# A change to a kernel

A Trainium2 kernel in raw Bass. Each change is traced through the code before it is run; then its result is given, and at the end why.

## The inputs

From the reference program:

~~~python
D_MODEL = 1024
BATCH = 1
SEQ = 256
DEPTH = 2
N_MIXERS = 2
N_META = 16
GDN_HEADS = 8
GDN_HEAD_DIM = 128
GDN_WIDTH = GDN_HEADS * GDN_HEAD_DIM
GDN_CONV = 4
CHUNK = 64
META_PAD = (-N_META) % CHUNK
SC_WIDTH = D_MODEL
SC_CONV = 3
D_FF = 2816
FFN_CONV = 3
N_LAYERS_A = (DEPTH + 1) // 2
N_LAYERS_B = DEPTH // 2
ALPHA = (2.0 * DEPTH) ** 0.25
BETA_INIT = (8.0 * DEPTH) ** -0.25
LN_EPS = 1e-5
RMS_EPS = 1e-6
L2_EPS = 1e-6
Q_BLOCK = 128
P_DIM = 256
MLA_HEADS = 8
MLA_NOPE = 64
MLA_ROPE = 32
MLA_V = 64
Q_LORA = 256
KV_LORA = 256
ROPE_BASE = 10000.0
SB_HEADS = 8
SB_DIM = 64
FOX_HEADS = 16
FOX_DIM = 64
D_FF_2 = ((-(-8 * D_MODEL // 3)) + 255) // 256 * 256
DEEPNORM_ALPHA = (2.0 * DEPTH) ** 0.25
DEEPNORM_BETA = (8.0 * DEPTH) ** -0.25
N_EVEN = (DEPTH + 1) // 2
N_ODD = DEPTH // 2
IN_A = Q_LORA + KV_LORA + MLA_ROPE
IN_B = 3 * SB_HEADS * SB_DIM
IN_C = 3 * FOX_HEADS * FOX_DIM + FOX_HEADS
MIX_A = MLA_HEADS * MLA_V + SB_HEADS * SB_DIM
def setup_inputs(seed=0):
    out = dict(first_inputs(seed))
    for name, value in second_inputs(seed + 1).items():
        if name != "x":
            out[name + "_2"] = value
    return out
def setup_inputs(seed=0):
    import zlib
    import numpy as np
    out = dict(_drawn_inputs(seed))
    spreads = {}
    factors = {'a_norm': 8.0, 'a_q_norm_2': 8.0, 'a_kv_norm_2': 8.0, 'ple_b_gate_2': 8.0}
    for name, (base, spread) in spreads.items():
        noise = np.random.default_rng([zlib.crc32(name.encode()), seed]).standard_normal(out[name].shape)
        drawn = base * np.exp(spread * noise) if base else spread * noise
        out[name] = __import__('jax').numpy.asarray(drawn.astype(out[name].dtype))
    for name, factor in factors.items():
        out[name] = (out[name] * factor).astype(out[name].dtype)
    return out
~~~

## The kernel

This version passes the check below. Parts that the changes do not touch are left out, as marked.

~~~python
from contextlib import ExitStack
import numpy as np
import concourse.bass as bass
from concourse import mybir
F32 = mybir.dt.float32
F32R = mybir.dt.float32r
ALU = mybir.AluOpType
ACT = mybir.ActivationFunctionType
AX = mybir.AxisListType.X
P = 128
D = 1024
KT = D // P
SEQ, META = 256, 16
L = SEQ + META
FF = 2816
FT = FF // P
HEADS_A = 8
CH = 128
PROB = 17
SUB = 16
ALPHA = 4.0 ** 0.25
RING = 4
# ... lines 23 to 28 left out
U = {}
NU = 0
for _n, _c in _SIZES:
    U[_n] = NU
# ... lines 33 to 57 left out
ROW_BASE = {}
# ... lines 59 to 69 left out
LAST_ORDER = [_last_order(n) for n in range(8)]
# ... lines 71 to 78 left out
def _bank_uses():
    names = ["gates", "decay1", "decay2", "decay3", "decay4", "mean", "ss_k", "rk"]
# ... lines 81 to 92 stand in the diff
SUB_BANKS = [(0, 1, 14), (2, 3, 10), (4, 5, 6), (7, 8, 9, 11, 12, 13)]
SUB_PLACE = {_j: (_b, PROB * sum(SUB - 1 - _i for _i in _js[:_n])) for _b, _js in enumerate(SUB_BANKS) for _n, _j in enumerate(_js)}
GROUPS = [slice(0, 6), slice(6, 12), slice(12, PROB)]
CHUNK = [slice(0, META), slice(META, META + CH), slice(META + CH, L)]
Q_PART = [slice(0, META + CH), slice(META + CH, L)]
PART = [slice(0, N_MIX - CH), slice(N_MIX - CH, N_MIX)]
def conv_unit(j):
    return U["kq"] + j if j < 12 else U["qv"] + j - 12
# ... lines 101 to 104 left out
def build(nc, w, h0, par, ca, cb, cs, pin, out):
    with ExitStack() as ctx:
        sems = {}
        def S(name):
            if name not in sems:
                sems[name] = ctx.enter_context(nc.semaphore(name))
            return sems[name]
        def sb(name, shape, dt=F32, where=ctx):
            return where.enter_context(nc.sbuf_tensor(name, shape, dt))
        raw = sb("raw", [P, RING, D])
        w_hi = sb("w_hi", [P, RING, D], F32R)
# ... lines 116 to 119 left out
        x_hi = sb("x_hi", [P, KT, L], F32R)
        x_lo = sb("x_lo", [P, KT, L], F32R)
# ... lines 122 to 125 left out
        negmean = sb("negmean", [P, RING])
# ... lines 127 to 134 left out
        bank = [ctx.enter_context(nc.psum_tensor(f"bank{i}", [P, 512], F32)) for i in range(8)]
        acc, misc = bank[:4], bank[4:]
# ... lines 137 to 148 left out
        with ExitStack() as gdn:
            con_g = sb("con_g", [P, NCA - 2 * P], where=gdn)
            kqv = sb("kqv", [P, 24, L], where=gdn)
# ... lines 152 to 158 left out
            packed = sb("packed", [P, 2, P], where=gdn)
# ... lines 160 to 170 left out
            col = sb("col", [P, 9, PROB], where=gdn)
            e_last = sb("e_last", [P, 8], where=gdn)
            masks = sb("masks", [P, 3, P], F32R, where=gdn)
# ... lines 174 to 180 stand in the diff
        av = sb("av", [P, 2, N_MIX])
# ... lines 182 to 187 left out
        probT = sb("probT", [P, 2, 384])
# ... lines 189 to 217 left out
        with ExitStack() as fox:
# ... lines 219 to 221 left out
            dn = sb("dn", [P, SEQ], F32R, where=fox)
            yp_hi = sb("yp_hi", [P, KT, SEQ], F32R, where=fox)
            yp_lo = sb("yp_lo", [P, KT, SEQ], F32R, where=fox)
            v_f = sq[:, :, :].rearrange("p a n -> p (a n)")[:, 0:2048].rearrange("p (i g n) -> p i g n", i=2, g=2)
# ... lines 226 to 235 left out
        def v_banks(g):
            first = U["f_v"] + 2 * g
            return [acc[first % RING], acc[(first + 1) % RING]]
# ... lines 239 to 250 left out
        def was_read(eng, name):
            b, n = BANK_USE[name]
            eng.wait_ge(S(f"misc{b}_free"), n + 1)
# ... lines 254 to 257 left out
        def one_head(base, hd, sign=0):
# ... lines 259 to 297 left out
        def _(pe):
# ... lines 299 to 306 left out
            def panels(u0, n, N, x_set=None, x=(x_hi, x_lo)):
                def body(u, s, j, x_before=None):
                    slot = s % RING
                    start_unit(u, s)
                    for k in range(KT):
                        if x_before is not None:
                            pe.wait_ge(S("x_ready"), x_before + k + 1)
                        c = slice(k * P, k * P + P)
                        mm = three(acc[slot][:, 0:N], w_hi[:, slot, c], w_lo[:, slot, c], x[0][:, k, 0:N],
                                   x[1][:, k, 0:N], k == 0, k == KT - 1)
                    mm.then_inc(S("unit_done"), 1)
# ... lines 318 to 324 stand in the diff
                    for q, u in enumerate((u0, u0 + 1)):
                        if i == 0:
                            pe.wait_ge(S("lo_ready"), u + 1)
                            pe.wait_ge(S("acc_used"), released + q if released < u0 else u0)
                            pe.wait_ge(S("x_hi"), hi + 1)
                        elif q == 0:
                            pe.wait_ge(S("x_hi"), hi + i + 1)
                        o = acc[u % RING][:, 0:N]
                        mm = pe.matmul(o, w_hi[:, u % RING, c], x[0][:, k, 0:N], start=(i == 0), stop=False)
                        if i == q == 0 and owed[0]:
# ... lines 335 to 340 stand in the diff
                    for u in (u0, u0 + 1):
                        mm = pe.matmul(acc[u % RING][:, 0:N], w_hi[:, u % RING, c], x[1][:, k, 0:N], start=False, stop=(i == KT - 1))
                        if i == KT - 1:
                            mm.then_inc(S("unit_done"), 1)
            def pair_by_tile(u0, N, x_set, x):
                for k in range(KT):
                    pe.wait_ge(S("x_ready"), X_LO_BEFORE[x_set] + k + 1)
                    c = slice(k * P, k * P + P)
                    for u in (u0, u0 + 1):
# ... lines 350 to 352 left out
                        if k == KT - 1:
                            mm.then_inc(S("unit_done"), 1)
# ... lines 355 to 358 left out
            def variance(n, N):
                pe.wait_ge(S("sq_sum"), n + 1)
                pe.matmul(misc[0][:, 0:N], C("ones"), hs[:, 0:N], start=True, stop=True).then_inc(S("ln_var"), 1)
# ... lines 362 to 492 left out
            def decayed_q(b):
                o = take(f"qg{b}")
                for i in range(2):
                    mm = pe.matmul(o[:, 256 * i:256 * i + 256], one_head(64, 2 * b - 2 + i), two_parts(1, 64)[:, META:L], start=True, stop=True)
                mm.then_inc(filled(f"qg{b}"), 1)
# ... lines 498 to 575 left out
            pe.wait_ge(S("own_set"), 1)
            pe.wait_ge(S("sub_in"), 16)
# ... lines 578 to 586 stand in the diff
                    first_product(lv, g)
# ... lines 588 to 590 left out
                if lv == 4:
                    pe.wait_ge(S("kqv_silu"), 12)
                    grams(1, 0, 8, "kq1")
                    grams(2, 0, 8, "kq2")
                elif lv == 5:
                    pe.wait_ge(S("kqv_silu"), 16)
# ... lines 597 to 601 left out
            pe.wait_ge(S("packed"), 2)
# ... lines 603 to 607 left out
            pe.matmul(o[:, 0:P], Y[:, 0, :], v_beta[:, 0, :], start=True, stop=True).then_inc(filled("vn0"), 1)
            decayed_q(2)
            turned("kt2", [kqv[:, hd, CHUNK[1]] for hd in heads_of(1)])
            for c in range(2):
                turned(f"vt{c + 1}", [kqv[:, 16 + hd, CHUNK[c + 1]] for hd in heads_of(0)])
            pe.wait_ge(S("v_spread"), 1)
            was_read(pe, "kt0")
            for i in range(2):
                o = take(f"s1.{i}")
# ... lines 617 to 632 stand in the diff
                was_read(pe, f"vn1.{i}")
                o = take(f"s2.{i}")
                for hd in heads_of(i):
                    mm = pe.matmul(o[:, quarter(hd)], k_dec[:, 1 + hd, :], v_new[:, hd, :], start=True, stop=True)
                mm.then_inc(filled(f"s2.{i}"), 1)
# ... lines 638 to 738 left out
            def softmax_heads(n, base, scores, v):
                def score(hd):
                    if base + hd >= 2:
                        pe.wait_ge(S("sm_max"), base + hd - 1)
                    scores(hd).then_inc(S("sm_scores"), 1)
                def turn(hd):
                    g = base + hd
                    pe.wait_ge(S("sm_probs"), g + 1)
                    if g >= 2:
                        pe.wait_ge(S("sm_turned_copied"), g - 1)
                    o = misc[2 + hd % 2]
                    for j in range(3):
                        mm = pe.transpose(o[:, j * P:j * P + P], prob[:, g % 2, j * P:j * P + P], C("ident"))
                    mm.then_inc(S("sm_turned"), 1)
                def times_v(hd):
                    g = base + hd
# ... lines 755 to 762 stand in the diff
                    pe.matmul(ob[rows, 0:256], v(0, hd), pT[:, 0:256], start=True, stop=False)
                    pe.matmul(ob[rows, 128:256], v(1, hd), pT[:, 256:384], start=False, stop=True).then_inc(S("pv_done"), 1)
# ... lines 765 to 772 left out
            def mla_scores(hd):
                pe.wait_ge(S("sm_max"), hd) if hd else pe.wait_ge(S("acc_used"), U["m_out"])
                scores_mla(hd).then_inc(S("sm_scores"), 1)
            def mla_turn(hd):
                pe.wait_ge(S("sm_probs"), hd + 1)
                if hd:
                    pe.wait_ge(S("sm_turned_copied"), hd)
                for j in range(3):
                    mm = pe.transpose(misc[3][:, j * P:j * P + P], prob[:, hd % 2, j * P:j * P + P], C("ident"))
                mm.then_inc(S("sm_turned"), 1)
# ... lines 783 to 836 left out
            def ffn_and_ple(i, n, up, dn, proj, gate):
# ... lines 838 to 840 left out
                pe.wait_ge(S("acc_used"), dn + 2)
# ... lines 842 to 849 stand in the diff
            pair_by_tile(U["f_f"], SEQ, "ple", (yp_hi, yp_lo))
# ... lines 851 to 853 left out
            pe.wait_ge(S("acc_used"), U["f_v"] - 2)
            tokens(U["f_v"], KT, yp_hi, yp_lo, v_banks(0))
            pe.wait_ge(S("dn_ready"), 1)
            pe.wait_ge(S("sel_set"), 1)
            pe.wait_ge(S("acc_used"), U["f_v"])
# ... lines 859 to 867 left out
        def _(act):
# ... lines 869 to 873 left out
            def row_mean(u, s):
                if s in ROW_BASE:
                    slot = loaded(u, s)
                    if ROW_BASE[s]:
                        act.wait_ge(S("w_mean"), u + (ROW_BASE[s] - s))
                    A(unused[:, :], raw[:, slot, :], ACT.Identity, scale=-1.0 / D, accum_out=negmean[:, slot:slot + 1]).then_inc(S("w_mean"), 1)
            def split(u, s):
                if s >= NU:
                    return
                slot = loaded(u, s)
                if s >= RING:
                    act.wait_ge(S("unit_done"), u - (RING - 1))
                if s in ROW_BASE:
                    act.wait_ge(S("w_mean"), u + (ROW_BASE[s] - s + 1))
                    A(w_hi[:, slot, :], raw[:, slot, :], ACT.Identity, bias=negmean[:, slot:slot + 1]).then_inc(S("hi_ready"), 1)
                else:
                    A(w_hi[:, slot, :], raw[:, slot, :], ACT.Copy).then_inc(S("hi_ready"), 1)
            def ahead(u, s):
                split(u + RING, s + RING)
                row_mean(u + (RING + 1), s + RING + 1)
# ... lines 894 to 951 left out
            act.wait_ge(S("unit_done"), 1)
# ... lines 953 to 964 left out
            def first_tap(j):
                u = conv_unit(j)
                act.wait_ge(S("unit_done"), u + 1)
                if j >= 2:
                    act.wait_ge(S("kqv_silu"), j - 1)
                A(conv_a[:, j % 2, :], acc[u % RING][:, 0:L], ACT.Copy, scale=one_of(j * 4 + 3, "a_conv")).then_inc(S("tap0"), 1)
                if j < 23:
# ... lines 972 to 981 stand in the diff
            def conv_units(j0, n):
# ... lines 983 to 986 left out
            act.dma_start(T[:, 0:SUB - 1, :], cs).then_inc(S("sub_in"), 16)
# ... lines 988 to 1016 left out
            def z_unit(u, i):
                act.wait_ge(S("unit_done"), u + 1)
# ... lines 1019 to 1028 left out
            def scaled(name, dst, kind, which):
                o = bank_of(act, name)
                for i, (j, p) in enumerate(which):
                    a = A(dst[:, j, :], o[:, P * i:P * i + P], ACT.Copy, scale=col[:, kind, p:p + 1])
# ... lines 1033 to 1038 stand in the diff
            scaled("vt0", v_beta, K_NORM, [(0, 0)])
            o = bank_of(act, "vn0")
            A(v_new0, o[:, 0:P], ACT.Copy).then_inc(freed("vn0"), 1)
            keys(1)
            o = bank_of(act, "s1.0")
            A(state1[:, 0:4, :], o[:, :].rearrange("p (a n) -> p a n", a=4), ACT.Copy).then_inc(freed("s1.0"), 1)
            o = bank_of(act, "o0")
# ... lines 1046 to 1051 stand in the diff
            def new_values(c):
                for i in range(2):
# ... lines 1054 to 1061 left out
            for i in range(2):
                o = bank_of(act, f"o1.{i}")[:, :].rearrange("p (a n) -> p a n", a=4)
                A(sq[:, 4 * i:4 * i + 4, META - OFF_MIX:PART[0].stop], o, ACT.Square)
                A(kqv[:, 4 * i:4 * i + 4, CHUNK[1]], o, ACT.Copy).then_inc(freed(f"o1.{i}"), 1)
# ... lines 1066 to 1072 left out
            A(x_hi[:, :, PART[0]], r[:, :, PART[0]], ACT.Copy).then_inc(S("x_hi_early"), 1)
# ... lines 1074 to 1081 left out
            def up_phase(u0, N, conv):
                base = ups[0] * FT
# ... lines 1084 to 1216 left out
            A(v_s[:, 0, :], misc[0][:, :], ACT.Copy).then_inc(S("acc_used"), 2)
            A(v_s[:, 1, :], misc[1][:, :], ACT.Copy).then_inc(S("acc_used"), 2)
            act.wait_ge(S("unit_done"), U["m_ukn"] + 1)
            split(U["m_out"], U["m_out"])
            for j in range(2):
                u = U["m_uq"] + j
                act.wait_ge(S("unit_done"), u + 1)
# ... lines 1224 to 1227 left out
            def exponents(g):
                act.wait_ge(S("sm_max"), g + 1)
                act.wait_ge(S("sm_turned"), g - 1)
# ... lines 1231 to 1234 left out
            def softmax_heads(n, base, ob):
                for hd in range(n):
                    g = base + hd
                    if hd >= 2:
# ... lines 1239 to 1244 stand in the diff
                act.wait_ge(S("sm_turned"), g + 1)
                if g >= 2:
                    act.wait_ge(S("pv_done"), pv(g - 1))
                A(probT[:, g % 2, :], misc[2 + hd % 2][:, 0:384], ACT.Copy).then_inc(S("sm_turned_copied"), 1)
# ... lines 1249 to 1252 left out
            def o_high(m, ob, pvs):
                act.wait_ge(S("pv_done"), pvs)
                A(x_hi[:, ob + m, 0:SEQ], acc[m % 4][:, 0:SEQ], ACT.Copy).then_inc(S("x_hi"), 1)
            def mla_exp(hd):
                act.wait_ge(S("sm_max"), hd + 1)
                if hd >= 2:
                    act.wait_ge(S("sm_turned"), hd - 1)
# ... lines 1260 to 1270 stand in the diff
            def sb_soft(hd):
# ... lines 1272 to 1275 left out
                A(z, misc[hd % 2][:, 0:384], ACT.Abs).then_inc(S("sb_abs"), 1)
# ... lines 1277 to 1280 left out
            def sb_att(hd):
# ... lines 1282 to 1284 left out
                A(att_s[:, hd % 2, :], misc[hd % 2][:, 0:384], ACT.Exp).then_inc(S("sb_att"), 1)
            def sb_high(m):
                act.wait_ge(S("sb_pv"), 2 * m + 2)
                A(x_hi[:, 4 + m, 0:SEQ], acc[m % 2][:, 0:SEQ], ACT.Copy).then_inc(S("x_hi"), 1)
            sb_soft(0)
            act.wait_ge(S("unit_done"), U["m_ukv"] + 1)
            A(v_m[:, 0, :], misc[2][:, :], ACT.Copy)
            A(v_m[:, 1, :], misc[3][:, :], ACT.Copy).then_inc(S("acc_used"), 4)
            for i in range(9):
                if i + 1 < 8:
                    sb_soft(i + 1)
# ... lines 1296 to 1313 stand in the diff
                act.wait_ge(S("ple_h"), k + 1)
                A(yp_hi[:, k, 0:SEQ], h[:, k, 0:SEQ], ACT.Copy).then_inc(S("x_hi"), 1)
            def ffn_and_ple(i, n, up, dn, proj, gate):
# ... lines 1317 to 1320 left out
                for j in range(2):
                    u = proj + j
                    act.wait_ge(S("unit_done"), u + 1)
# ... lines 1324 to 1357 left out
            for j in range(16):
# ... lines 1359 to 1377 left out
                elif j == 3:
                    act.wait_ge(S("f_act"), 2)
                    A(fl[0:16, 1, :], fl[0:16, 1, :], ACT.Ln, bias=1.0).then_inc(S("f_act"), 1)
                elif j == 9:
                    act.wait_ge(S("dcum"), 1)
                    act.wait_ge(S("fox_zero"), 1)
# ... lines 1384 to 1399 stand in the diff
            ffn_and_ple(1, 7, U["up3"], U["down3"], U["proj1"], U["gate1"])
        @block.vector
        def _(dve):
# ... lines 1403 to 1409 left out
            def split(u, s):
                if s >= NU:
                    return
                slot = s % RING
                dve.wait_ge(S("hi_ready"), u + 1)
                if s in ROW_BASE:
                    V.scalar_tensor_tensor(out=w_lo[:, slot, :], in0=raw[:, slot, :], scalar=negmean[:, slot:slot + 1], in1=w_hi[:, slot, :].bitcast(F32), op0=ALU.add, op1=ALU.subtract).then_inc(S("lo_ready"), 1)
                else:
                    V.tensor_tensor(w_lo[:, slot, :], raw[:, slot, :], w_hi[:, slot, :].bitcast(F32), ALU.subtract).then_inc(S("lo_ready"), 1)
            def ahead(u, s):
                split(u + RING - 1, s + RING - 1)
# ... lines 1421 to 1487 left out
            def conv(j):
                taps(j)
                ahead(conv_unit(j), conv_unit(j))
            def taps(j):
                u = conv_unit(j)
                a, c = acc[u % RING], conv_a[:, j % 2, :]
                dve.wait_ge(S("tap0"), j + 1)
                for n in range(1, 4):
                    if n > 1:
                        dve.wait_ge(S("taps"), j * 2 + (n - 1))
                    v = V.scalar_tensor_tensor(out=c[:, n:L], in0=a[:, 0:L - n], scalar=one_of(j * 4 + (3 - n), "a_conv"), in1=c[:, n:L], op0=ALU.mult, op1=ALU.add)
                    v.then_inc(S("taps" if n < 3 else "taps_done"), 1)
# ... lines 1500 to 1505 stand in the diff
            link(V.tensor_tensor(gt[low, 2, :], gt[low, 2, :], gt[low, 1, :], ALU.add))
            link(V.tensor_scalar(gt[low, 2, :], gt[low, 2, :], exp_a[low, :], -1.0, ALU.mult, ALU.mult))
# ... lines 1508 to 1524 stand in the diff
                link(V.tensor_copy(hi, src))
                return V.tensor_tensor(lo, src, hi.bitcast(F32), ALU.subtract)
            def of_heads(kind):
                return col[:, kind, 1:PROB].rearrange("p (h c) -> p c h", c=2)
# ... lines 1529 to 1544 left out
            V.tensor_scalar(last_g[64:72, :], con[64:72, CA["ident"] + 64:CA["ident"] + 72], rows_b[64:72, CHUNK[1].stop - 1:CHUNK[1].stop], None, ALU.mult).then_inc(S("rk_set"), 1)
# ... lines 1546 to 1601 left out
                V.tensor_tensor(by_block(Y[:, GROUPS[g], :]), y_own[:, GROUPS[g], :].unsqueeze(2).to_broadcast([P, n, 8, SUB]), block_of(n), ALU.mult).then_inc(S("y_set"), 1)
# ... lines 1603 to 1616 left out
            for lv in LEVELS:
                for g in range(3):
                    masked(lv, g)
                for j in range(4 * lv - 4, 4 * lv - 1):
                    conv(j)
                if lv == 6:
                    taps(4 * lv - 1)
                for g in range(3):
# ... lines 1625 to 1633 stand in the diff
                    with_decay(2, "kq2", QK)
                elif lv == 5:
                    with_decay(0, "kq0", QK)
                    with_decay(3, "kq3", QK)
                    with_decay(4, "kq4", QK)
            def decayed(b):
                o = bank_of(dve, f"qg{b}")
                q = kqv[:, 8 + 2 * b - 2:8 + 2 * b, META:L]
                V.tensor_tensor(q, q, o[:, :].rearrange("p (a n) -> p a n", a=2), ALU.mult).then_inc(freed(f"qg{b}"), 1)
            def values(v):
# ... lines 1644 to 1647 left out
            def q_sums(part):
                o = bank_of(dve, f"ss_q{part}")
                cols = Q_PART[part]
                V.tensor_scalar(q_eps[:, cols], o[top, 0:cols.stop - cols.start], 1e-6 * P, 1e-12 * P, ALU.mult, ALU.add).then_inc(freed(f"ss_q{part}"), 1)
            decayed(1)
            decayed(2)
            was_read(dve, "vn0")
            V.tensor_tensor(v_wide, v_new0.unsqueeze(1).to_broadcast([P, 8, P]), C("heads").unsqueeze(2).to_broadcast([P, 8, P]), ALU.mult).then_inc(S("v_spread"), 1)
            dve.wait_ge(S("k_norm"), 1)
            values(1)
# ... lines 1658 to 1665 stand in the diff
                for i in range(2):
                    for v in (3, 4) if i else (1, 2):
                        was_read(dve, f"vt{v}")
                    o = bank_of(dve, f"ks{c}.{i}")
                    for n, hd in enumerate(range(4 * i, 4 * i + 4)):
                        p = problem(hd, c - 1)
# ... lines 1672 to 1683 stand in the diff
                for n, hd in enumerate(range(4 * i, 4 * i + 4)):
                    v = V.scalar_tensor_tensor(out=state2[:, hd, :], in0=state1[:, hd, :], scalar=e_last[:, hd:hd + 1], in1=o[:, P * n:P * n + P], op0=ALU.mult, op1=ALU.add)
                v.then_inc(freed(f"s2.{i}"), 1)
            residual(2)
            was_read(dve, "ss_q0")
            def variance_rows(part):
                o = bank_of(dve, f"ss{part}")
                cols = PART[part]
                V.scalar_tensor_tensor(out=o_rows[:, cols], in0=o[top, 0:cols.stop - cols.start], scalar=1.0 / P, in1=q_eps[:, OFF_MIX + cols.start:OFF_MIX + cols.stop],
                                       op0=ALU.mult, op1=ALU.add).then_inc(S("o_var"), 1)
# ... lines 1694 to 1701 left out
            for i in range(2):
                was_read(dve, f"o1.{i}")
# ... lines 1704 to 1709 stand in the diff
                V.scalar_tensor_tensor(out=r[:, 4 * i:4 * i + 4, PART[1]], in0=acc[i][:, :].rearrange("p (a n) -> p a n", a=4), scalar=par_col("a_norm", 0), in1=z_gate[:, 4 * i:4 * i + 4, PART[1]],
                                       op0=ALU.mult, op1=ALU.mult).then_inc(S("o2_scaled"), 1)
            for i, hds in enumerate((slice(0, 3), slice(3, 6), slice(6, 8))):
                n = PART[0].stop * (hds.stop - hds.start)
# ... lines 1714 to 1720 stand in the diff
            dve.sem_inc(S("o_gated"), 1)
            one_over_rows(1)
            dve.wait_ge(S("x_hi_early"), 1)
            V.tensor_tensor(x_lo[:, :, PART[0]], r[:, :, PART[0]], x_hi[:, :, PART[0]].bitcast(F32), ALU.subtract)
# ... lines 1725 to 1728 left out
            for i in range(2):
                x_hi_n[0] += 4
                dve.wait_ge(S("x_hi"), x_hi_n[0])
                V.tensor_tensor(x_lo[:, 4 * i:4 * i + 4, PART[1]], r[:, 4 * i:4 * i + 4, PART[1]], x_hi[:, 4 * i:4 * i + 4, PART[1]].bitcast(F32), ALU.subtract).then_inc(S("x_ready"), 4)
            ups = [0]
            def up_phase(u0, N, conv):
                base = ups[0] * FT
                cbase = sum(up_conv[:ups[0]]) * FT
                def second_half(gate, u, s, j):
                    times_rstd(gate, u + 1, s + 1, N).then_inc(S("ffn_tg"), 1)
                    dve.wait_ge(S("ffn_tg"), j + (base + 1))
                    dve.sem_inc(S("acc_used"), 1)
                def pair(u, s, j, last=False):
                    par = (s - u0) // 2 % 2
                    M = N - 2 if conv is not None else N
                    t, gate = tu[:, par, :], tg[:, par, :]
                    times_rstd(t, u, s, N).then_inc(S("ffn_tu"), 1)
                    dve.wait_ge(S("ffn_tu"), j + (base + 1))
                    dve.sem_inc(S("acc_used"), 1)
# ... lines 1748 to 1788 left out
                dve.sem_inc(S("acc_used"), 1)
# ... lines 1790 to 1792 left out
                dve.sem_inc(S("acc_used"), 1)
# ... lines 1794 to 1803 left out
                dve.sem_inc(S("acc_used"), 1)
# ... lines 1805 to 1883 left out
                V.scalar_tensor_tensor(out=lo[odd, g + 1, :], in0=o[64:128, 0:SEQ], scalar=c, in1=hi[64:128, g + 1, :].bitcast(F32), op0=ALU.mult, op1=ALU.subtract).then_inc(S("acc_used"), 1)
# ... lines 1885 to 1937 left out
            def mla_max(hd):
                pb = hd % 2
                dve.wait_ge(S("sm_scores"), hd + 1)
                if hd >= 2:
                    dve.wait_ge(S("sm_exp"), hd - 1)
                for cols, j in ((slice(0, 128), 0), (slice(128, 384), 1)):
                    v = V.tensor_tensor_reduce(out=smx[:, pb, cols], in0=misc[2][:, cols], in1=CBv("mla_mask")[:, cols], scale=-96.0 ** -0.5, scalar=3.0e38, op0=ALU.add, op1=ALU.min, accum_out=stat[:, pb, 0, j:j + 1])
                v.then_inc(S("sm_max"), 1)
# ... lines 1946 to 1951 left out
            def sb_remains(hd):
# ... lines 1953 to 1955 left out
                V.scalar_tensor_tensor(out=rem_s[:, hd % 2, :], in0=misc[hd % 2][:, 0:384], scalar=0.0, in1=smx[:, 2 + hd % 2, :], op0=ALU.max, op1=ALU.add).then_inc(S("sb_rem"), 1)
            mixed_n = [0]
            def mixed_low(tile, bank):
                x_hi_n[0] += 1
                dve.wait_ge(S("x_hi"), x_hi_n[0])
                V.tensor_tensor(x_lo[:, tile, 0:SEQ], bank[:, 0:SEQ], x_hi[:, tile, 0:SEQ].bitcast(F32), ALU.subtract).then_inc(S("o_split"), 1)
# ... lines 1962 to 1978 stand in the diff
                    mixed_low(i // 2 - 1, acc[2 + (i // 2 - 1) % 2])
# ... lines 1980 to 1982 left out
            def ffn_and_ple(i, n, up, dn, proj, gate):
# ... lines 1984 to 1989 left out
                def gated(m):
# ... lines 1991 to 1994 left out
                    V.tensor_tensor(h[:, m, 0:SEQ], h[:, m, 0:SEQ], g, ALU.add).then_inc(S("ple_h"), 1)
                def low_of(k):
                    if i == 0:
                        dve.wait_ge(S("x_hi"), X_HI_BEFORE["ple"] + k + 1)
# ... lines 1999 to 2031 left out
                V.scalar_tensor_tensor(out=lo[odd, g + 1, :], in0=o[64:128, 0:SEQ], scalar=c, in1=hi[64:128, g + 1, :].bitcast(F32), op0=ALU.mult, op1=ALU.subtract).then_inc(S("acc_used"), 1)
# ... lines 2033 to 2056 left out
        def _(pool):
            pool.sem_inc(S("a_ready"), 2)
            G = nc.gpsimd
            def squares(n, N):
                order = LAST_ORDER[n]
# ... lines 2062 to 2076 left out
            def add_up(c, j, N):
                if j:
                    pool.wait_ge(S("h_added"), 7 * c + j)
                a = G.tensor_tensor(hs[:, 0:N], (hs if j else h[:, 0])[:, 0:N], h[:, j + 1, 0:N], ALU.add)
                a.then_inc(S("h_added"), 1)
                if j == KT - 2:
                    pool.wait_ge(S("h_added"), 7 * c + 7)
                    pool.sem_inc(S("h_sum"), 1)
# ... lines 2085 to 2093 left out
            def low_parts(i, n, N, M):
                for j in range(FT):
# ... lines 2096 to 2103 left out
                    for a in range(2 * j - KT, min(2 * j - KT + 2, KT - 1)) if KT // 2 <= j < KT else ():
                        add_up(2 * i + 1, a, N)
                    if 13 <= j < 13 + KT:
                        centre(2 * i + 1, j - 13, N)
            for half in range(2):
                pool.wait_ge(S(f"h0_in{half}"), 16)
# ... lines 2110 to 2117 stand in the diff
            G.tensor_copy(masks[:, 1, :], C("causal"))
            G.tensor_copy(pick[:, :], C("pick"))
            G.tensor_copy(masks[:, 2, :], C("meta")).then_inc(S("masks_set"), 1)
# ... lines 2121 to 2126 stand in the diff
            was_read(pool, "ss_k")
            def square_q(j):
                pool.wait_ge(S("kqv_silu"), 8 + j + 1)
                G.tensor_tensor(sq[:, j, :], kqv[:, 8 + j, :], kqv[:, 8 + j, :], ALU.mult).then_inc(S("q_squared"), 1)
# ... lines 2131 to 2137 left out
            def z_low(i):
                u = U["z"] + i
                pool.wait_ge(S("hi_ready"), u + 1)
                pool.wait_ge(S("lo_ready"), u)
                G.tensor_tensor(w_lo[:, u % RING, :], raw[:, u % RING, :], w_hi[:, u % RING, :].bitcast(F32), ALU.subtract).then_inc(S("lo_ready"), 1)
# ... lines 2143 to 2145 left out
            G.tensor_tensor(by_block(Y[:, GROUPS[1], :]), y_own[:, GROUPS[1], :].unsqueeze(2).to_broadcast([P, 6, 8, SUB]), block_of(6), ALU.mult).then_inc(S("y_mid_set"), 1)
            pool.wait_ge(S("y_set"), 2)
# ... lines 2148 to 2150 left out
                square_q(j)
# ... lines 2152 to 2158 stand in the diff
            for k in range(KT):
# ... lines 2160 to 2168 left out
            for k in range(4, KT):
                pool.wait_ge(S("ln_times"), k - 3)
                G.tensor_scalar(h[:, k, 0:SEQ], r[:, k, 0:SEQ], par_col("ln_g3", k), par_col("ln_b3", k), ALU.mult, ALU.add).then_inc(S("ln_h"), 1)
            G.memset(q_sl[:, :, :].bitcast(F32), 0.0).then_inc(S("q_sl_zero"), 1)
            for k in range(4):
                pool.wait_ge(S("ln_scaled"), k + 1)
                G.tensor_scalar(h[:, k, 0:SEQ], r[:, k, 0:SEQ], par_col("ln_b3", k), None, ALU.add).then_inc(S("ln_h"), 1)
# ... lines 2176 to 2252 left out
    for hd in range(16):
# ... lines 2254 to 2320 left out
def _parameters(v):
# ... lines 2322 to 2325 left out
    conv = v["a_conv"][0]
# ... lines 2327 to 2366 left out
~~~

## The check

Each version is built for the chip and then run in the instruction-level simulator with its race detector on. The run must end, and the outputs must be finite and agree with the reference within bounds. A version can fail by a data race, a semaphore race, a deadlock, NaN or inf, wrong values, a read of memory that it has not written, or a refusal by the build. The simulator fills memory that was never written with NaN and refuses most reads of bytes that still belong to an earlier tile.

## Change 1, to the kernel above

~~~diff
--- before.py
+++ after.py
@@ -81,12 +81,12 @@
     names += [f"kk{b}" for b in range(5)]
     names += [f"u{b}" for b in range(4)] + [f"xb{n}" for n in range(5)]
     extra = {4: ["kq1", "kq2"], 5: ["kq0", "kq3", "kq4"],
-             6: ["kt0", "kt1", "vt0", "qg1", "vn0", "qg2", "kt2", "vt1", "vt2", "s1.0", "s1.1", "o0", "qg3", "qg4", "vt3", "vt4"]}
+             6: ["kt0", "kt1", "vt0", "qg1", "vn0", "qg2", "kt2", "vt1", "vt2", "s1.0", "s1.1", "o0", "vt3", "vt4"]}
     for lv in LEVELS:
         names += [f"mx{lv}.{g}" for g in range(3)]
         names += [f"{n}{lv}.{g}" for g in range(3) for n in (("xt", "ty") if lv < 6 else ("ty",))]
         names += extra[lv]
-    names += ["ks1.0", "ks1.1", "ss_q0", "vn1.0", "vn1.1", "o1.0", "o1.1", "s2.0", "s2.1"]
+    names += ["ks1.0", "ks1.1", "qg3", "qg4", "ss_q0", "vn1.0", "vn1.1", "o1.0", "o1.1", "s2.0", "s2.1"]
     names += ["ks2.0", "ks2.1", "ss0", "vn2.0", "vn2.1", "ss_q1", "sp0.0", "sp0.1", "sp0.2", "ss1", "sp1.0", "sp1.1"]
     return {n: (i % 4, i // 4) for i, n in enumerate(names)}
 BANK_USE = _bank_uses()
@@ -174,7 +174,7 @@
             state1, state2 = E[:, 0:8, :], E[:, 8:16, :]
             v_new, v_new0, v_wide = T[:, 0:8, :], T[:, 16, :], T[:, 8:16, :]
             scratch = X[:, :, :].rearrange("p a n -> p (a n)")
-            e_own, y_own = [scratch[:, 272 * i:272 * i + 272].rearrange("p (a n) -> p a n", n=SUB) for i in range(2)]
+            e_own, y_own = [scratch[:, i:i + 272].rearrange("p (a n) -> p a n", n=SUB) for i in (0, PROB * P - 272)]
             BETA, NEG_G, TO_END, E_G, SS, K_SCALE, K_DEC, K_NORM, NEG_E = range(9)
         cv = sb("cv", [P, 2, N_MIX])
         sl = sb("sl", [P, 2, N_MIX])
@@ -318,7 +318,7 @@
                 if x_set is not None:
                     body(u0, u0, 0, X_LO_BEFORE[x_set])
                 units(pe, u0 + (x_set is not None), n - (x_set is not None), body)
-            def first_pair(u0, N, x_set, order, released, x=(x_hi, x_lo)):
+            def first_pair(u0, N, x_set, order, released, x=(x_hi, x_lo), between=None):
                 hi, lo = X_HI_BEFORE[x_set], X_LO_BEFORE[x_set]
                 for i, k in enumerate(order):
                     c = slice(k * P, k * P + P)
@@ -335,6 +335,8 @@
                             mm.then_inc(S("unit_done"), 1)
                             owed[0] = 0
                         pe.matmul(o, w_lo[:, u % RING, c], x[0][:, k, 0:N], start=False, stop=False)
+                    if i == 2 and between is not None:
+                        variance(*between)
                 for i, k in enumerate(order):
                     pe.wait_ge(S("x_ready"), lo + i + 1)
                     c = slice(k * P, k * P + P)
@@ -578,9 +580,13 @@
             for b in range(4):
                 sub_rows(b)
             panels(z0 + 5, 3, L)
-            pe.wait_ge(S("y_set"), 2)
-            pe.wait_ge(S("y_mid_set"), 1)
             for n in range(5):
+                if n == 0:
+                    pe.wait_ge(S("y_set"), 1)
+                elif n == 1:
+                    pe.wait_ge(S("y_mid_set"), 1)
+                elif n == 3:
+                    pe.wait_ge(S("y_set"), 2)
                 turned(f"xb{n}", [Y[:, p, :] for p in range(4 * n, min(4 * n + 4, PROB))])
             for lv in LEVELS:
                 for g in range(3):
@@ -617,16 +623,18 @@
                 pe.matmul(o[:, 0:512], k_dec[:, 0, :], v_wide[:, 4 * i:4 * i + 4, :], start=True, stop=True).then_inc(filled(f"s1.{i}"), 1)
             o = take("o0")
             pe.matmul(o[:, 0:P], v_new0, QK[:, 0, :], start=True, stop=True).then_inc(filled("o0"), 1)
-            decayed_q(3)
-            decayed_q(4)
             for c in range(2):
                 turned(f"vt{c + 3}", [kqv[:, 16 + hd, CHUNK[c + 1]] for hd in heads_of(1)])
             k_times_state(1, state1)
+            decayed_q(3)
+            decayed_q(4)
             pe.wait_ge(S("q_squared"), 8)
             square_sums("ss_q0", Q_PART[0])
             for g in range(1, 3):
                 was_read(pe, f"ty6.{g}")
             solved(1)
+            for b in range(1, 5):
+                was_read(pe, f"qg{b}")
             now = q_times_state(1, state1)
             for i in range(2):
                 was_read(pe, f"kt{i + 1}")
@@ -755,8 +763,8 @@
                     pe.wait_ge(S("sm_turned_copied"), g + 1)
                     rows = slice(64 * (hd % 2), 64 * (hd % 2) + 64)
                     ob = acc[(hd // 2) % 4]
-                    if hd == 0:
-                        pe.wait_ge(S("acc_used"), U["f_out"] if base else U["m_out"])
+                    if hd in (0, 2):
+                        pe.wait_ge(S("acc_used"), U["f_out"] - (4 if hd == 0 else 0))
                     if hd % 2 == 0 and hd >= 8:
                         pe.wait_ge(S("o_split"), o_base[0] + hd // 2 - 3)
                     pT = probT[:, g % 2, :]
@@ -842,8 +850,7 @@
                 four(proj, p_hi[:, i], p_lo[:, i], proj_out(gate, 0))
                 pe.wait_ge(S("acc_used"), dn + 4)
                 four(proj + 1, p_hi[:, i], p_lo[:, i], proj_out(gate, 1))
-                first_pair(gate, SEQ + 2, f"ln{n}", LAST_ORDER[n], dn + 5)
-                variance(n, SEQ)
+                first_pair(gate, SEQ + 2, f"ln{n}", LAST_ORDER[n], dn + 5, between=(n, SEQ))
                 pe.wait_ge(S("acc_used"), gate)
                 panels(gate + 2, 6, SEQ + 2)
             ffn_and_ple(0, 5, U["up2"], U["down2"], U["proj0"], U["gate0"])
@@ -972,10 +979,6 @@
                     split(u + RING, u + RING)
                     if j < 22:
                         row_mean(u + (RING + 1), u + RING + 1)
-                else:
-                    row_mean(u + RING, u + RING)
-                    split(u + RING, u + RING)
-                    row_mean(u + (RING + 1), u + RING + 1)
             def silu(j):
                 act.wait_ge(S("taps_done"), j + 1)
                 A(kqv[:, j, :], conv_a[:, j % 2, :], ACT.Silu).then_inc(S("kqv_silu"), 1)
@@ -1033,6 +1036,8 @@
                 a.then_inc(freed(name), 1)
             def keys(i):
                 scaled(f"kt{i + 1}", k_dec, K_DEC, [(1 + hd, problem(hd, 0)) for hd in range(4 * i, 4 * i + 4)])
+            act.wait_ge(S("kqv_silu"), 24)
+            A(packed[:, 1, :].rearrange("p (a n) -> p a n", a=8), kqv[:, 16:24, CHUNK[0]], ACT.Copy).then_inc(S("packed"), 1)
             scaled("kt0", k_dec, K_DEC, [(0, 0)])
             keys(0)
             act.wait_ge(S("k_norm"), 1)
@@ -1046,6 +1051,10 @@
             meta = o[:, 0:P].rearrange("p (a n) -> p a n", a=8)[:, :, OFF_MIX:META]
             A(kqv[:, 0:8, OFF_MIX:META], meta, ACT.Copy).then_inc(freed("o0"), 1)
             act.preload_act_table_set("sqrt_and_others")
+            last = conv_unit(23)
+            row_mean(last + RING, last + RING)
+            split(last + RING, last + RING)
+            row_mean(last + RING + 1, last + RING + 1)
             def deviation_of(part):
                 act.wait_ge(S("o_var"), part + 1)
                 A(o_rows[:, PART[part]], o_rows[:, PART[part]], ACT.Sqrt).then_inc(S("o_std"), 1)
@@ -1239,6 +1248,10 @@
                         exponents(g)
                     if hd >= 1:
                         after(g - 1, hd - 1, ob)
+                    if hd == 1:
+                        values_copied(1)
+                    elif hd == 4:
+                        ahead(U["f_v"] + 7, U["f_v"] + 7)
                 after(base + n - 1, n - 1, ob)
                 o_high(n // 2 - 1, ob, pv(base + n))
             def after(g, hd, ob):
@@ -1260,11 +1273,6 @@
                 pb = hd % 2
                 A(prob[:, pb, 0:128], smx[:, pb, 0:128], ACT.Exp, bias=stat[:, pb, 0, 0:1], scale=-1.0, accum_out=stat[:, pb, 1, 0:1])
                 A(prob[:, pb, 128:384], smx[:, pb, 128:384], ACT.Exp, bias=stat[:, pb, 0, 1:2], scale=-1.0, accum_out=stat[:, pb, 1, 1:2]).then_inc(S("sm_exp"), 1)
-            def mla_copy(hd):
-                act.wait_ge(S("sm_turned"), hd + 1)
-                if hd >= 2:
-                    act.wait_ge(S("pv_done"), hd - 1)
-                A(probT[:, hd % 2, :], misc[3][:, 0:384], ACT.Copy).then_inc(S("sm_turned_copied"), 1)
             def mla_high(m):
                 act.wait_ge(S("pv_done"), 2 * m + 2)
                 A(x_hi[:, m, 0:SEQ], acc[2 + m % 2][:, 0:SEQ], ACT.Copy).then_inc(S("x_hi"), 1)
@@ -1296,18 +1304,14 @@
                 if i < 8:
                     mla_exp(i)
                     sb_att(i)
-                if 1 <= i < 4:
+                if 1 <= i < 5:
                     row_mean(U["m_out"] + i, U["m_out"] + i)
-                    split(U["m_out"] + i, U["m_out"] + i)
-                if i == 4:
-                    row_mean(U["m_out"] + 4, U["m_out"] + 4)
-                if i:
-                    mla_copy(i - 1)
                 if i >= 2 and i % 2 == 0:
                     sb_high(i // 2 - 1)
                 if i >= 3 and i % 2:
                     mla_high(i // 2 - 1)
             mla_high(3)
+            act.wait_ge(S("hi_ready"), U["m_out"] + RING)
             x_hi_n[0] += 8
             layer_norm(4, SEQ)
             def y_copy(k):
@@ -1384,16 +1388,21 @@
                     A(dn[0:16, :], fl[0:16, 4, :], ACT.Copy).then_inc(S("dn_hi"), 1)
                 elif j == 10:
                     mean_read(6, SEQ)
+            def values_copied(g):
+                act.wait_ge(S("unit_done"), U["f_v"] + 4 * g + 4)
+                act.wait_ge(S("acc_used"), U["f_v"] + 4 * g)
+                for half in range(2):
+                    A(v_f[:, half, g, :], v_banks(g)[half][:, :], ACT.Copy).then_inc(S("acc_used"), 2)
             for g in range(2):
                 for j in range(4):
                     u = U["f_v"] + 4 * g + j
-                    act.wait_ge(S("unit_done"), u + 1)
-                    ahead(u, u)
+                    if g == 0 or j < 3:
+                        act.wait_ge(S("unit_done"), u + 1)
+                        ahead(u, u)
                     if g == 1 and j < 2:
                         exponents(8 + j)
-                act.wait_ge(S("acc_used"), U["f_v"] + 4 * g)
-                for half in range(2):
-                    A(v_f[:, half, g, :], v_banks(g)[half][:, :], ACT.Copy).then_inc(S("acc_used"), 2)
+                if g == 0:
+                    values_copied(0)
             softmax_heads(16, 8, 0)
             x_hi_n[0] += 8
             layer_norm(6, SEQ)
@@ -1500,6 +1509,7 @@
                 dve.wait_ge(S("taps_done"), j + 1)
                 dve.sem_inc(S("acc_used"), 1)
             ahead(U["ba"], U["ba"])
+            ahead(conv_unit(0), conv_unit(0))
             dve.wait_ge(S("gate_act"), 5)
             link(V.tensor_scalar(gt[low, 2, :], ba[low, 0:L], one_of(0, "dt_bias")[low], 0.0, ALU.add, ALU.max))
             dve.sem_inc(S("acc_used"), 1)
@@ -1508,17 +1518,19 @@
             for c in range(3):
                 v = V.tensor_tensor_scan(gt[low, 0, CHUNK[c]], C("ones", low, CHUNK[c].stop - CHUNK[c].start), gt[low, 2, CHUNK[c]], 0.0, ALU.mult, ALU.add)
             link(v)
-            conv(0)
+            taps(0)
+            ahead(conv_unit(1), conv_unit(1))
             V.tensor_copy(rows_a[64:96, :], gt[64:96, 0, :])
             V.tensor_copy(rows_r[64:96, 0, :], gt[64:96, 0, :])
             for c in range(3):
                 v = V.tensor_scalar(rows_a[96:128, CHUNK[c]], gt[96:128, 0, CHUNK[c]], -1.0, gt[96:128, 0, CHUNK[c].stop - 1:CHUNK[c].stop], ALU.mult, ALU.add)
             link(v)
             V.tensor_tensor(rows_r[96:128, 0, :], gt[64:96, 0, :], rows_r[64:96, 0, :].bitcast(F32), ALU.subtract).then_inc(S("g_parts"), 1)
-            conv(1)
+            taps(1)
+            ahead(conv_unit(2), conv_unit(2))
             dve.wait_ge(S("gate_act"), 6)
             spread(wide_a, slice(0, P), rows_a).then_inc(S("rows_set"), 1)
-            conv(2)
+            taps(2)
             conv(3)
             def halves(dst, i, base, src):
                 hi, lo = rows_r[base:base + 8, i, dst], rows_r[base + 32:base + 40, i, dst]
@@ -1625,9 +1637,7 @@
                     if lv < 6:
                         updated(lv, g, "xt", X, 0)
                     updated(lv, g, "ty", Y, 1)
-                if lv == 6:
-                    ahead(conv_unit(23), conv_unit(23))
-                else:
+                if lv < 6:
                     conv(4 * lv - 1)
                 if lv == 4:
                     with_decay(1, "kq1", QK)
@@ -1658,8 +1668,6 @@
             values(2)
             o = bank_of(dve, "s1.1")
             V.tensor_copy(state1[:, 4:8, :], o[:, :].rearrange("p (a n) -> p a n", a=4)).then_inc(freed("s1.1"), 1)
-            decayed(3)
-            decayed(4)
             values(3)
             values(4)
             def residual(c):
@@ -1672,12 +1680,15 @@
                         v = V.scalar_tensor_tensor(out=v_beta[:, p, :], in0=o[:, P * n:P * n + P], scalar=col[:, NEG_E, p:p + 1], in1=v_beta[:, p, :], op0=ALU.mult, op1=ALU.add)
                     v.then_inc(freed(f"ks{c}.{i}"), 1)
             residual(1)
+            decayed(3)
+            decayed(4)
             q_sums(0)
             for i in range(2):
                 taps_of = prm[:, PC[f"f_conv{i}"]:PC[f"f_conv{i}"] + 3 * FT].rearrange("p (j n) -> p j n", n=3)
                 total = fsum[:, i * FT:i * FT + FT]
                 link(V.tensor_tensor(total, taps_of[:, :, 0], taps_of[:, :, 1], ALU.add))
                 link(V.tensor_tensor(total, total, taps_of[:, :, 2], ALU.add))
+            ahead(conv_unit(23), conv_unit(23))
             was_read(dve, "s1.0")
             for i in range(2):
                 o = bank_of(dve, f"s2.{i}")
@@ -1704,6 +1715,7 @@
             was_read(dve, "o0")
             link(V.scalar_tensor_tensor(out=r[:, :, PART[0]], in0=kqv[:, 0:8, OFF_MIX:CHUNK[1].stop], scalar=par_col("a_norm", 0), in1=z_gate[:, :, PART[0]], op0=ALU.mult, op1=ALU.mult))
             one_over_rows(0)
+            q_sums(1)
             for i in range(2):
                 dve.wait_ge(S("o2_done"), i + 1)
                 dve.wait_ge(S("o_squared"), i + 1)
@@ -1714,7 +1726,6 @@
                 o = bank_of(dve, f"sp0.{i}")
                 v = V.tensor_tensor(r[:, hds, PART[0]], r[:, hds, PART[0]], o[:, 0:n].rearrange("p (a n) -> p a n", n=PART[0].stop), ALU.mult)
                 v.then_inc(freed(f"sp0.{i}"), 1)
-            q_sums(1)
             was_read(dve, "ss_q1")
             variance_rows(1)
             was_read(dve, "sp0.2")
@@ -1962,17 +1973,31 @@
                 mixed_n[0] += 1
                 dve.wait_ge(S("o_split"), mixed_n[0])
                 dve.sem_inc(S("x_ready"), 1)
+            def mla_copy(hd):
+                dve.wait_ge(S("sm_turned"), hd + 1)
+                if hd >= 2:
+                    dve.wait_ge(S("pv_done"), hd - 1)
+                V.tensor_copy(probT[:, hd % 2, :], misc[3][:, 0:384]).then_inc(S("sm_turned_copied"), 1)
+            def row_high(i):
+                u = U["m_out"] + i
+                dve.wait_ge(S("unit_done"), u - (RING - 1))
+                dve.wait_ge(S("w_mean"), ROW_BASE[u] + 1)
+                V.tensor_scalar(w_hi[:, u % RING, :], raw[:, u % RING, :], negmean[:, u % RING:u % RING + 1], None, ALU.add).then_inc(S("hi_ready"), 1)
             sb_remains(0)
             mla_max(0)
             for i in range(9):
                 if i + 1 < 8:
                     sb_remains(i + 1)
+                if i:
+                    mla_copy(i - 1)
                 if i < 8:
                     mla_norm(i)
+                if i + 1 < 8:
+                    mla_max(i + 1)
                 if 1 <= i < 4:
                     ahead(U["m_ukn"] + i, U["m_ukn"] + i)
-                if i + 1 < 8:
-                    mla_max(i + 1)
+                if 2 <= i < 5:
+                    row_high(i - 1)
                 if i >= 2 and i % 2 == 0:
                     mixed_low(4 + i // 2 - 1, acc[(i // 2 - 1) % 2])
                 if i >= 3 and i % 2:
@@ -2110,8 +2135,6 @@
             for k in (4, 6):
                 pool.wait_ge(S("x_hi"), k // 2 + 1)
                 G.tensor_tensor(x_lo[:, k:k + 2, :], h[:, k:k + 2, :], x_hi[:, k:k + 2, :].bitcast(F32), ALU.subtract).then_inc(S("x_low"), 1)
-            for j in range(KT - 1):
-                add_up(0, j, L)
             pool.wait_ge(S("con_in"), 16)
             pool.wait_ge(S("con_g_in"), 16)
             G.tensor_copy(masks[:, 0, :], C("ident"))
@@ -2121,6 +2144,9 @@
             for j in range(HEADS_A):
                 pool.wait_ge(S("kqv_silu"), j + 1)
                 G.tensor_tensor(sq[:, j, :], kqv[:, j, :], kqv[:, j, :], ALU.mult).then_inc(S("k_squared"), 1)
+                for a in (2 * j, 2 * j + 1) if j < 4 else ():
+                    if a < KT - 1:
+                        add_up(0, a, L)
             def pack(i, j0):
                 G.tensor_copy(packed[:, i, :].rearrange("p (a n) -> p a n", a=8), kqv[:, j0:j0 + 8, CHUNK[0]]).then_inc(S("packed"), 1)
             pack(0, 0)
@@ -2152,7 +2178,6 @@
             for j in range(KT):
                 centre(0, j, L)
             pool.wait_ge(S("kqv_silu"), 24)
-            pack(1, 16)
             squares(0, N_MIX)
             low_parts(0, 0, N_MIX, N_FFN0)
             squares(1, N_FFN0)
~~~

### Trace

1. Hunks in diff order.
- `_bank_uses`: `qg3`, `qg4` move behind `ks1.1`, which renumbers misc banks.
- `y_own` moves to scratch columns 1904..2176 of `X`.
- `first_pair` gains `between`, which calls `variance` after its third tile (misc[0], `ln_var`).
- The `xb` transposes wait on `y_set` and `y_mid_set` separately.
- PE issues `decayed_q(3)` and `decayed_q(4)` after `k_times_state(1, ...)`, with new `was_read` lines for qg1..4.
- PE `times_v` waits on `acc_used` at hd 0 and hd 2. `ffn_and_ple` passes `between`.
- ACT: the j=23 preparation in `first_tap` moves behind the sqrt table preload. The second `packed` copy moves from Pool to ACT.
- ACT softmax: `values_copied(1)` and one `ahead` move into the head loop.
- `mla_copy` moves from ACT to DVE. The m_out+1..3 high splits move from ACT to DVE as `row_high`, with a new ACT wait on `hi_ready`.
- DVE: `ahead` calls are regrouped around `taps`, and `decayed` and `q_sums(1)` move.
- Pool: `add_up(0, ...)` is spread over the `sq` loop.

2. Banks qg3/qg4. The names now run vt3, vt4, ks1.0, ks1.1, qg3, qg4, ss_q0. PE issues `turned("vt3"/"vt4")`, `k_times_state(1, state1)`, `decayed_q(3)`, `decayed_q(4)`, `square_sums("ss_q0")`. DVE frees `values(3)`, `values(4)`, `residual(1)`, `decayed(3)`, `decayed(4)`, `q_sums(0)`. Both sequences match the table. The query product then waits for qg1..4 to be read, and that release is the increment on the in-place multiply of q, so q is final. Closed.

3. `y_own`. `X` holds 17*128 = 2176 columns, so 1904..2176 fits and covers part of problem 14 and all of 15 and 16. Does an early X write reach it? xb0 covers problems 0..3, xb1 4..7 and xb2 8..11, all ending at column 1536. xb3 starts at problem 12, and PE waits for `y_set` 2 first, after `y_mid_set` 1. The last readers of `y_own` have finished by then. The readers of `e_own` at 0..272 are in lines left out.

4. `between`. At i=2 PE has already passed `x_hi` hi+3 and the `acc_used` waits of i=0. `variance` then waits on `sq_sum`, which Pool raises. The squares order is in left-out lines; nothing printed makes Pool wait for this pair's products.

5. Fox values. Group 0 copies raise `acc_used` to f_v+4, which is the hd 0 wait if f_out = f_v+8. hd 2 waits for f_out, reached by `values_copied(1)` at ACT hd 1, after `after(8, 0)`. PE at times_v(0) needs `sm_turned_copied` 9, raised before it. No cycle shows. Whether acc[0] lies outside `v_banks(1)` depends on f_v mod 4, in left-out lines.

6. j=23 move. `first_tap(22)` splits unit last+3, so `hi_ready` reaches last+4, which is what DVE's moved `ahead(conv_unit(23))` needs. The split of last+4 comes later on ACT, and only the following projection uses it. Closed.

7. `packed`. Pool raises it once and ACT once, while PE waits for 2, so either order meets it only when both copies are done. ACT has `kqv_silu` 24 first. Closed.

8. `mla_copy` on DVE. Head hd waits for `sm_turned` hd+1 and for `pv_done` hd-1 when hd is at least 2, then reads misc[3] and writes `probT`. At i=1 PE's `mla_turn(0)` needs `sm_probs` 1, from the norm of i=0 on DVE, already issued. `mla_max(2)` waits for `sm_exp` 1, from ACT's first `mla_exp`. No cycle among these.

9. `row_high`. Operands: `w_hi` is F32R in SBUF, `raw` and `negmean` are F32, and the vector engine may take a [P,1] scalar. It waits `unit_done` u-3 and `w_mean` ROW_BASE[u]+1, the same values ACT's `split` used. Does the order of `hi_ready` on DVE still work?
DVE's `ahead(u, s)` is `split(u + RING - 1, ...)`, and `split` begins with `dve.wait_ge(S("hi_ready"), u + 1)`. So `ahead(m_ukn + i)` needs `hi_ready` = m_ukn + i + 4.

10. What is m_out - m_ukn? ACT prints `act.wait_ge(S("unit_done"), U["m_ukn"] + 1)` followed by `split(U["m_out"], U["m_out"])`, the pattern of handling unit u and splitting u+RING, giving m_out = m_ukn+4. The widths agree: the 256-to-512 key and value maps take one unit each (2*4 tiles of 8) and `m_uq` takes two, so four units. The old ACT loop split m_out+1..3 at i=1..3, while DVE called `ahead(m_ukn+1..3)`. The table itself is in left-out lines.

11. Run the DVE loop with m_out = M, m_ukn = M-4.
- i=1: `ahead(M-3)` splits M and waits for `hi_ready` M+1, raised by ACT's `split(M)`. It passes. `row_high` is skipped, since `2 <= i < 5`.
- i=2: `ahead(M-2)` splits M+1 and waits for `hi_ready` M+2. The next line, `row_high(i - 1)` = `row_high(1)`, is the one that raises `hi_ready` to M+2. It stands behind the wait on the same queue.

12. Could another engine raise `hi_ready` to M+2? ACT's loop now has only `row_mean(U["m_out"] + i, ...)`, which raises `w_mean`. ACT's next step on that semaphore is `act.wait_ge(S("hi_ready"), U["m_out"] + RING)`, itself a wait for M+4. In the old code ACT split M+1 at i=1, which met DVE's i=2 wait. That increment is gone. The Trainium skill's hang page names an unsatisfiable semaphore wait as a usual cause of a kernel hang. DVE stops at i=2, so `mla_copy(2)` and later norms never come, and PE and ACT stall after it.

13. Pool's `add_up` now finishes after `kqv_silu` 4, so `h_sum` is later. The PE position of `mean` is in left-out lines, though its bank name precedes `ss_k`, which needs `kqv_silu` 8. No failure shown.

14. Weighing: the DVE wait of step 11 cannot be met on any schedule if m_out = m_ukn+4, and the printed pattern and widths support that distance. With five units between them the loop would pass. The unseen bank and `e_own` questions are weaker. The forecast is a hang, with the vector queue waiting for its own later increment of `hi_ready`.

Verdict before the run: it deadlocks (chance of passing: 17 in 100).

### Result

The version failed with a data race.

~~~text
RaceCondition: Single-core race (core 0)
WRITE(kqv) without proper synchronization with prior op READ(kqv) which is Pool instruction #42, but this WRITE is only synchronized with Pool instructions through #41.
Prior Instruction I-14633 :  PL TensorTensor wait:S[kqv_silu]>=13 out=[dt.float32@sq_set+1088:[[2176, 128], [1, 272]]] in=[dt.float32@kqv_set+3264:[[6528, 128], [1, 272]], dt.float32@kqv_set+3264:[[6528, 128], [1, 272]]] op=AluOpType.mult  update:S[q_squared]++1
Current Instruction I-12125 : DVE TensorTensor wait:S[misc3_filled]>=17 out=[dt.float32@kqv_set+3280:[[6528, 128], [272, 2], [1, 256]]] in=[dt.float32@kqv_set+3280:[[6528, 128], [272, 2], [1, 256]], dt.float32@bank7_set:[[512, 128], [1, 512]]] op=AluOpType.mult  update:S[misc3_free]++1
~~~

## Trying a fix

The write is `decayed(3)`, starting at 3280 = 12*272+16. The read is Pool's `square_q(4)`: `kqv_silu` 13 = 8+4+1, offset 3264 = 12*272. Step 7 closed `packed` by counting copies only. `pack(1, 16)` stood behind the squares on Pool, so PE's wait for `packed` 2 also ordered them before `decayed_q(3)`. Moving the copy to ACT drops that order; PE's `q_squared` 8 comes after both products. A repair must order squares 4 to 7 before both in-place multiplies. Raising PE's existing wait covers both through `filled`, keeping the ACT copy. Steps 11 and 12 likely name a second fault: `ahead` waits for `hi_ready` that `row_high` raises behind it. The patch issues `row_high` first; its `w_mean` wait follows ACT's `split` of `m_out`.

~~~diff
--- before.py
+++ after.py
@@ -627,7 +627,7 @@
                 turned(f"vt{c + 3}", [kqv[:, 16 + hd, CHUNK[c + 1]] for hd in heads_of(1)])
             k_times_state(1, state1)
+            pe.wait_ge(S("q_squared"), 8)
             decayed_q(3)
             decayed_q(4)
-            pe.wait_ge(S("q_squared"), 8)
             square_sums("ss_q0", Q_PART[0])
             for g in range(1, 3):
@@ -1995,8 +1995,8 @@
                 if i + 1 < 8:
                     mla_max(i + 1)
+                if 2 <= i < 5:
+                    row_high(i - 1)
                 if 1 <= i < 4:
                     ahead(U["m_ukn"] + i, U["m_ukn"] + i)
-                if 2 <= i < 5:
-                    row_high(i - 1)
                 if i >= 2 and i % 2 == 0:
                     mixed_low(4 + i // 2 - 1, acc[(i // 2 - 1) % 2])
~~~

PE cannot fill qg3 or qg4 before all eight squares are done, so both multiplies follow Pool's reads. Pool formerly had to pass those squares before `packed` 2, an earlier PE wait, so the raised wait should add no cycle. With `row_high` first, `ahead` finds its count of `hi_ready`, and no total changes. The remaining risk lies behind this race: `between`, the fox value banks and other orders that Pool's removed copy gave. Chance of passing: 60 in 100.

The patched version passed the check.

The run confirms the repaired order of `square_q` and `decayed`; the patched version was not run on a chip. Raising the wait cures the fault and keeps the copy on ACT. "Both in-place multiplies" need not each follow all of squares 4 to 7: `decayed(3)` needs 4 and 5 and `decayed(4)` needs 6 and 7, so the patch also holds the first behind 6 and 7, which the rule does not ask. The `row_high` hunk, untested alone and resting on the left-out unit table, is not proven.

## Why change 1 failed

The rule comes from the message: no write may overtake a pending read of the same bytes without an order between them. Before the change Pool's queue order, carried by its second `packed` increment, protected the queries; after it the wait for 2 takes from Pool only the increment of `pack(0, 0)`, which stands before these squares, and from ACT that of its copy. The Trainium skill's architecture page calls unsynchronised concurrent access a real hazard, so a chip could square already decayed queries (not run).

The trace in hindsight. Step 7 went wrong: it says "PE waits for 2, so either order meets it only when both copies are done" and ends "Closed." It checked the count but not what Pool's removed increment had also ordered. Step 2 also closed too soon: "so q is final" considered PE reading the product, and never listed Pool as a reader of the bytes being overwritten.

The hang of steps 9 to 12 would be a different fault. The patched version changes it: `row_high(i - 1)` now precedes `ahead(U["m_ukn"] + i, ...)` in the same trip, so `hi_ready` is raised before the wait. The hang is likely real, given step 10's distance of four, but no run showed it: the first run ended at the race in an earlier phase, and the second already had the new order. Step 14 ranked the hang as the first failure without that earlier pair.

To carry over. When an instruction that increments a semaphore moves to another engine or goes away, list the earlier work on the old engine that its increment also ordered. Then check each access behind the wait that touches the same bytes as that work, where either of the two writes, for another order.
